# A change to a kernel

A Trainium2 kernel in raw Bass. Each change is traced through the code before it is run; then its result is given, and at the end why.

## The inputs

From the reference program:

~~~python
D_MODEL = 1024
BATCH = 1
SEQ = 256
DEPTH = 2
GRID_W = 64
NA_HEADS = 8
NA_HEAD_DIM = 64
NA_WIN_R = 8
NA_WIN_C = 16
NA_W = NA_HEADS * NA_HEAD_DIM
MLA_HEADS = 4
MLA_Q_RANK = 384
MLA_KV_RANK = 256
MLA_NOPE = 128
MLA_ROPE = 64
MLA_V = 128
MLA_QK = MLA_NOPE + MLA_ROPE
MLA_W = MLA_HEADS * MLA_V
GQA_HEADS = 8
GQA_KV_HEADS = 2
GQA_HEAD_DIM = 64
GQA_WINDOW = 128
GQA_Q_W = GQA_HEADS * GQA_HEAD_DIM
GQA_KV_W = GQA_KV_HEADS * GQA_HEAD_DIM
BLOCK = 128
N_BRANCH = 3
D_FF = 2816
CONV_W = 3
ROPE_THETA = 10000.0
EPS = 1e-6
NEG_INF = -1e30
IN_SPLITS = (3 * NA_W, MLA_Q_RANK, MLA_KV_RANK, MLA_ROPE, GQA_Q_W, 2 * GQA_KV_W, N_BRANCH * D_MODEL)
IN_W = 3 * NA_W + MLA_Q_RANK + MLA_KV_RANK + MLA_ROPE + GQA_Q_W + 2 * GQA_KV_W + N_BRANCH * D_MODEL
DEEPNORM_ALPHA = (2 * DEPTH) ** 0.25
DEEPNORM_BETA = (8 * DEPTH) ** -0.25
LN_EPS = 1e-5
ROPE_THETA_2 = 500000.0
ROPE_FRACTION = 4
RWKV_HEAD_DIM = 64
RWKV_DIM = D_MODEL // 2
RWKV_HEADS = RWKV_DIM // RWKV_HEAD_DIM
def setup_inputs(seed=0):
    out = dict(first_inputs(seed))
    for name, value in second_inputs(seed + 1).items():
        if name != "x":
            out[name + "_2"] = value
    return out
def setup_inputs(seed=0):
    import zlib
    import numpy as np
    out = dict(_drawn_inputs(seed))
    spreads = {}
    factors = {'b_gate': 8.0,
     'na_rpb': 3.345,
     'mla_qa_g': 8.0,
     'mla_kva_g': 6.646,
     'gqa_sink': 8.0,
     'ab_w_up_2': 8.0,
     'ab_a0_2': 8.0,
     'ab_k_k_2': 59.435,
     'ab_k_a_2': 23.604,
     'ab_lnx_g_2': 28.43,
     'ab_lnx_b_2': 26.437}
    for name, (base, spread) in spreads.items():
        noise = np.random.default_rng([zlib.crc32(name.encode()), seed]).standard_normal(out[name].shape)
        drawn = base * np.exp(spread * noise) if base else spread * noise
        out[name] = __import__('jax').numpy.asarray(drawn.astype(out[name].dtype))
    for name, factor in factors.items():
        out[name] = (out[name] * factor).astype(out[name].dtype)
    return out
~~~

## The kernel

This version passes the check below. Parts that the changes do not touch are left out, as marked.

~~~python
from contextlib import ExitStack
import numpy as np
import concourse.bass as bass
from concourse import mybir
F32 = mybir.dt.float32
F32R = mybir.dt.float32r
ALU = mybir.AluOpType
ACT = mybir.ActivationFunctionType
AX = mybir.AxisListType
P = 128
T = 256
D = 1024
# ... lines 13 to 17 left out
NRAW, NHI, NLO, AHEAD_HI, AHEAD_LO = 3, 4, 3, 3, 2
NSCR = 4
# ... lines 20 to 72 left out
    at, cols, n = {}, [], 0
    for name in names:
        at[name] = (n, c[name].shape[1])
        cols.append(c[name])
        n += c[name].shape[1]
    return at, np.ascontiguousarray(np.concatenate(cols, axis=1).astype(np.float32))
# ... lines 79 to 96 left out
    at, n = {}, 0
    for key, name, _ in param_list():
        w = -(-PARAM_LEN[name] // P)
        at[key] = n
# ... lines 101 to 104 left out
class Signals:
    def __init__(self, nc, stack, tag, table):
        self.nc, self.stack, self.tag, self.table = nc, stack, tag, table
        self.sems, self.count, self.named = {}, {}, {}
    def sem(self, name):
        if name not in self.sems:
            self.sems[name] = self.stack.enter_context(self.nc.semaphore(f"{self.tag}_{name}"))
        return self.sems[name]
    def up(self, name, *what, by=1):
        self.count[name] = self.count.get(name, 0) + by
        assert what not in self.named, what
        self.named[what] = (name, self.count[name])
        return self.sem(name)
    def same(self, what, as_):
        self.named[what] = self.named[as_]
    def at(self, *what):
        if self.table is None:
            return None, 0
        name, n = self.table[what]
        return self.sem(name), n
class Waits:
    def __init__(self, e):
        self.e, self.done, self.count, self.unit, self.scr = e, {}, {}, 0, {}
    def next(self, what):
        n = self.count.get(what, 0)
        self.count[what] = n + 1
        return n
    def wait_ge(self, sem, n):
        if n > 0 and n > self.done.get(sem.name, 0):
            self.done[sem.name] = n
            self.e.wait_ge(sem, n)
class Banks:
    def __init__(self, tiles, sig):
        self.tiles, self.sig = tiles, sig
        self.rings, self.at, self.of, self.back = {}, {}, {}, [0] * 8
        self.taken, self.takes = [0] * 8, 0
    def assign(self, **rings):
        self.rings, self.at = {k: sorted(r, key=lambda b: self.taken[b]) for k, r in rings.items()}, {k: 0 for k in rings}
    def take(self, w, key, ring="lin", readers=1):
        r = self.rings[ring]
        b = r[self.at[ring] % len(r)]
        self.at[ring] += 1
        self.takes += 1
        self.taken[b] = self.takes
        self.of[key] = b
        w.wait_ge(self.sig.sem(f"free{b}"), self.back[b])
        self.back[b] += readers
        self.sig.named[("free", key)] = (f"free{b}", self.back[b])
        return self.tiles[b]
    def full(self, key):
        return self.sig.up(f"full{self.of[key]}", "full", key)
    def tile(self, key):
        return self.tiles[self.of[key]]
    def free(self, key):
        return self.sig.sem(f"free{self.of[key]}")
class Job:
    def __init__(self, key, name, layer, rows, tiles, x, per_unit=None, kpart=None, xk=None, together=False, readers=1):
        self.key, self.name, self.layer, self.rows, self.tiles, self.x = key, name, layer, list(rows), tiles, x
        self.nk = len(self.rows)
        self.kpart = kpart or self.nk
        self.per_unit = per_unit or max(1, UNIT // (self.kpart * P))
        self.xk = xk or list(range(self.nk))
        self.together, self.readers = together, readers
class Split:
    def __init__(self, hi, lo, key, by_tokens=False):
        self.hi, self.lo, self.key, self.by_tokens = hi, lo, key, by_tokens
    def name(self, part, k, tb=1):
        return (self.key, part, k, tb) if self.by_tokens else (self.key, part, k)
def pieces(a, b):
    return [np.arange(c, c + P) for c in range(a, b, P)]
HALVES = [np.arange(0, HALF), np.arange(HALF, D)]
def program(nc, dram, places, before):
    tag = "a" if before is None else "b"
    top = ExitStack()
    sig = Signals(nc, top, tag, None if before is None else before["signals"])
    up, at = sig.up, sig.at
    at1, atA, atM, atW, atD, atP = places
    units, begun, unit_of, loads = [], {}, {}, {}
    names = [0]
    def sb(ctx, name, shape, dt=F32):
        names[0] += 1
        return ctx.enter_context(nc.sbuf_tensor(f"{tag}_{name}_{names[0]}", shape, dt))
    def ring(ctx, name, n, shape, dt=F32):
        return [sb(ctx, name, shape, dt) for _ in range(n)]
    banks = Banks([top.enter_context(nc.psum_tensor(f"{tag}_ps{b}", [P, 512], F32)) for b in range(8)], sig)
# ... lines 190 to 192 left out
    X = sb(top, "X", [P, 2, D])
    c1 = sb(top, "c1", [P, sum(w for _, w in at1.values())])
    H2 = sb(top, "H", [P, 8, 2, T], F32R)
    Hh, Hl = H2[:, :, 0, :], H2[:, :, 1, :]
    par = sb(top, "par", [P, atP[1]])
    nst = sb(top, "nst", [P, 16])
# ... lines 199 to 205 stand in the diff
    ALL, SOME, ATT = list(range(7)), [0, 1, 2], [3, 4, 5, 6]
    EVERY = list(range(8))
    def C(name, a=0, b=None):
        o, w = at1[name]
        return c1[:, o + a:o + (w if b is None else b)]
    def par_col(key, j=0):
        o = atP[0][key] + j
        return par[:, o:o + 1]
    ident, ones, half = C("ident"), C("ones"), C("half")
    eps_rms, eps_ln, eps_gn, zero = (C("eps", i, i + 1) for i in range(4))
    def unit_cols(u):
        return len(units[u][2]) * len(units[u][3])
    def weights_sp(e, w):
        off = 0
        for u in range(len(units)):
# ... lines 221 to 225 left out
            src = dram["w"][off:off + P * n].rearrange("(p n) -> p n", p=P)
            e.dma_start(raw[u % NRAW][:, 0:n], src).then_inc(up(f"w{u % NRAW}", "raw", u, by=16), 16)
            off += P * n
    def split_hi(e, w, u):
# ... lines 230 to 233 left out
        e.activation(whi[u % NHI][:, 0:n], raw[u % NRAW][:, 0:n], ACT.Copy).then_inc(up("w_hi", "whi", u))
    def split_lo(e, w, u):
        n = unit_cols(u)
        hi = whi[u % NHI][:, 0:n]
# ... lines 238 to 240 left out
        e.tensor_tensor(wlo[u % NLO][:, 0:n], raw[u % NRAW][:, 0:n], hi.bitcast(F32), ALU.subtract).then_inc(up("w_lo", "wlo", u))
    def ahead_act(e, w, job, j):
        for u in begun.get((job.key, j), []):
            while w.unit < min(u + AHEAD_HI + 1, len(units)):
                split_hi(e, w, w.unit)
                w.unit += 1
    def ahead_dve(e, w, job, j):
        for u in begun.get((job.key, j), []):
            while w.unit < min(u + AHEAD_LO + 1, len(units)):
                split_lo(e, w, w.unit)
                w.unit += 1
# ... lines 252 to 258 left out
        if job.key not in unit_of:
# ... lines 260 to 267 left out
        begun[(job.key, j)] = us
# ... lines 269 to 271 left out
    def three(e, w, job, out, u, q, k, c0, n, last, sem=None):
# ... lines 273 to 276 left out
        w.wait_ge(*at(*x.name("lo", kk)))
        e.matmul(out, wh, x.lo[:, kk, :], start=False, stop=False)
        ins = e.matmul(out, wl, x.hi[:, kk, :], start=False, stop=last)
        if sem is not None:
            ins.then_inc(sem)
    def tile_pe(e, w, job, j):
        if job.together and j == 1:
            return
        here = begin(job, j)
        if job.together and j == 0:
            (u, ks, _, ng), = here
            outs = [banks.take(w, (job.key, i), readers=job.readers)[:, 0:T] for i in range(ng)]
            w.wait_ge(*at("wlo", u))
            for k in ks:
                for i in range(ng):
                    three(e, w, job, outs[i], u, k, k, i * P, ng * P, k == job.nk - 1,
                          banks.full((job.key, i)) if k == job.nk - 1 else None)
            for i in range(1, ng):
                begin(job, i)
            sig.same(("unit", u), ("full", (job.key, ng - 1)))
            return
        out = banks.take(w, (job.key, j), readers=job.readers)[:, 0:T]
        for pi, (u, ks, gi, ng) in enumerate(here):
            w.wait_ge(*at("wlo", u))
            whole = pi == len(here) - 1
            for q, k in enumerate(ks):
                sem = None
                if q == len(ks) - 1:
                    sem = banks.full((job.key, j)) if whole else up("part", "unit", u)
                three(e, w, job, out, u, q, k, gi * P, ng * P, k == job.nk - 1, sem)
            if whole and gi == ng - 1:
                sig.same(("unit", u), ("full", (job.key, j)))
    def wide_pe(e, w, job, j):
        bank = banks.take(w, (job.key, j))
# ... lines 311 to 322 left out
    def row_blocks(job):
        units_ = [(j, pi) for j in range(len(job.tiles)) for pi in range(-(-job.nk // job.kpart))]
        early, late = units_[:-2], units_[-2:]
        return [(j, pi, tb) for j, pi in early for tb in range(2)] + [(j, pi, tb) for tb in range(2) for j, pi in late]
# ... lines 327 to 329 left out
    def row_pe(e, w, job, j, pi, tb, q0=0, q1=None, ring="lin"):
        u, ks, _, _ = begin(job, j)[pi]
        x, key, n = job.x, (job.key, j, tb), len(job.tiles[j])
        q1 = len(ks) if q1 is None else q1
        if pi == 0 and q0 == 0:
            banks.take(w, key, ring)
        out = banks.tile(key)[:, 0:n]
        w.wait_ge(*at("wlo", u))
        for q in range(q0, q1):
            k = ks[q]
            kk = job.xk[k]
            xh, xl = x.hi[:, kk, tb * P:tb * P + P], x.lo[:, kk, tb * P:tb * P + P]
            w.wait_ge(*at(*x.name("hi", kk, tb)))
            e.matmul(out, xh, part(u, n, q, 0, n, False), start=k == 0, stop=False)
            e.matmul(out, xh, part(u, n, q, 0, n, True), start=False, stop=False)
            w.wait_ge(*at(*x.name("lo", kk, tb)))
            ins = e.matmul(out, xl, part(u, n, q, 0, n, False), start=False, stop=k == job.nk - 1)
        if q1 < len(ks):
            return
        if k == job.nk - 1:
            ins.then_inc(banks.full(key))
            if tb == 1:
                sig.same(("unit", u), ("full", key))
        elif tb == 1:
            ins.then_inc(up("part", "unit", u))
# ... lines 355 to 364 left out
    def back_pe(e, w, rows_job, rows, job, j):
        bank = banks.take(w, (job.key, j))
        for tb in range(2):
            w.wait_ge(*at("free", (rows_job.key, 0, tb)))
            ins = e.transpose(bank[:, tb * P:tb * P + P], rows[:, tb, j * P:j * P + P], ident)
        ins.then_inc(banks.full((job.key, j)))
    def row_act(e, w, job, j, tb, dst):
        w.wait_ge(*at("full", (job.key, j, tb)))
        e.activation(dst, banks.tile((job.key, j, tb))[:, 0:len(job.tiles[j])], ACT.Copy).then_inc(banks.free((job.key, j, tb)))
    def ahead_to(e, w, split, n):
        while w.unit < min(n + 1, len(units)):
            split(e, w, w.unit)
# ... lines 377 to 454 stand in the diff
        w.wait_ge(*at("full", (job.key, j, tb)))
        if need is not None:
            w.wait_ge(*at(*need, tb))
        x, out = x_half(j, tb), banks.tile((job.key, j, tb))[:, :]
        if scale == 1.0:
            e.tensor_tensor(x, x, out, ALU.add).then_inc(banks.free((job.key, j, tb)))
        else:
            e.scalar_tensor_tensor(x, x, scale, out, ALU.mult, ALU.add).then_inc(banks.free((job.key, j, tb)))
    def rms_sum_act(e, w, key, j, tb, need):
        s = tst[:, tb, :]
        w.wait_ge(*at(*need))
        n = w.next("spare")
        if n:
            w.wait_ge(*at("spare", n - 1))
        e.activation(spare[:, :], x_half(j, tb), ACT.Square, accum_out=s[:, j:j + 1]).then_inc(up("sums", "spare", n))
        w.wait_ge(*at("spare", n))
        if j == 0:
            e.activation(s[:, 2:3], s[:, 0:1], ACT.Identity, bias=eps_rms, scale=1.0 / D).then_inc(up("sums", key, "sum0", tb))
        else:
            w.wait_ge(*at(key, "sum0", tb))
            e.activation(s[:, 3:4], s[:, 1:2], ACT.Sqrt, bias=s[:, 2:3], scale=1.0 / D).then_inc(up("x_root", key, "root", tb))
    def rms_diag_dve(e, w, key, tb):
        s = tst[:, tb, :]
        w.wait_ge(*at(key, "root", tb))
        e.reciprocal(s[:, 4:5], s[:, 3:4]).then_inc(up("x_rinv", key, "rinv", tb))
        w.wait_ge(*at(key, "rinv", tb))
        e.tensor_scalar(diag[:, tb, :], ident, s[:, 4:5], None, ALU.mult).then_inc(up("diag", key, "diag", tb))
    def ln_stats_dve(e, w, key, j, tb, need):
        w.wait_ge(*at(*need))
# ... lines 484 to 488 left out
    def ln_root_act(e, w, key, tb):
        s = tst[:, tb, :]
        w.wait_ge(*at(key, "mean", tb))
        e.activation(s[:, 3:4], s[:, 1:2], ACT.Sqrt, bias=eps_ln).then_inc(up("x_root", key, "root", tb))
    def ln_scale_dve(e, w, key, tb):
        s = tst[:, tb, :]
        w.wait_ge(*at(key, "root", tb))
        e.reciprocal(s[:, 4:5], s[:, 3:4]).then_inc(up("x_rinv", key, "rinv", tb))
        w.wait_ge(*at(key, "rinv", tb))
        e.scalar_tensor_tensor(s[:, 5:6], s[:, 0:1], -1.0, s[:, 4:5], ALU.mult, ALU.mult).then_inc(up("x_rinv", key, "offset", tb))
        e.tensor_scalar(x_half(0, tb), x_half(0, tb), s[:, 0:1], s[:, 4:5], ALU.subtract, ALU.mult).then_inc(up("x_n", key, "xn", 0, tb))
    def ln_scale_act(e, w, key, tb):
        s = tst[:, tb, :]
        w.wait_ge(*at(key, "offset", tb))
        e.activation(x_half(1, tb), x_half(1, tb), ACT.Identity, bias=s[:, 5:6], scale=s[:, 4:5]).then_inc(up("x_n_act", key, "xn", 1, tb))
# ... lines 504 to 520 left out
    def h_act(e, w, key, tb, first=False):
        for q in range(4):
# ... lines 523 to 525 left out
            e.activation(pair(Hh, q, tb), h_scr(q), ACT.Copy).then_inc(up("h_hi", key, "hi", 2 * q, tb))
            sig.same((key, "hi", 2 * q + 1, tb), (key, "hi", 2 * q, tb))
    def h_dve(e, w, key, gkey, bkey, tb, first=False):
        for n in range(5):
            if first and n == 3:
                ahead_to(e, w, split_lo, 0)
            if n < 4:
                bank = banks.tile(("xt", key, tb, n))
                if tb:
                    w.wait_ge(*at(key, "lo", 2 * n, 0))
# ... lines 536 to 544 left out
            if n:
                q = n - 1
                w.wait_ge(*at(key, "hi", 2 * q, tb))
                e.tensor_tensor(pair(Hl, q, tb), h_scr(q), pair(Hh, q, tb).bitcast(F32), ALU.subtract).then_inc(up("h_lo", key, "lo", 2 * q, tb))
# ... lines 549 to 554 left out
    def gains_pool(e, w, key, n, tb, plus):
# ... lines 556 to 558 left out
        if plus:
            w.wait_ge(*at(key, "gain", tb))
            e.tensor_tensor(x, x, gains[:, 1 if n else 0, :], ALU.add if n else ALU.mult).then_inc(up("x_ready", "x_ready", n, tb))
            return
        if n == 0:
            w.wait_ge(*at(key, "rinv", tb))
# ... lines 565 to 567 left out
        ins.then_inc(up("x_gain", key, "gain", tb))
    def result_dve(e, w, key, n, tb):
# ... lines 570 to 572 left out
        for j in range(2):
            e.scalar_tensor_tensor(x_half(j, tb), x_half(j, tb), s[:, 0:1], gains[:, 0, HALF * j:HALF * j + HALF], ALU.subtract, ALU.mult).then_inc(up("x_n", key, "xn", j, tb))
        w.wait_ge(*at(key, "root", tb))
# ... lines 576 to 589 left out
        for n, (j, tb) in enumerate(row_done(job)):
# ... lines 591 to 601 left out
    def end_dve(e, w, job, key, kind, gkey, bkey, scale, need=None):
        last = last_unit(job)
        for n, (j, tb) in enumerate(row_done(job)):
# ... lines 605 to 621 left out
    def rot_pe(e, w, job, j, tn):
        tile_pe(e, w, job, j)
        if job.together and j < 2:
            return
        if j:
            turn_pe(e, w, job, j - 1, tn)
# ... lines 628 to 632 left out
        bank = banks.take(w, ("perm", job.key, j))
# ... lines 634 to 649 left out
    def turn_dve(e, w, job, j, tn, place):
# ... lines 651 to 655 left out
        dst, scale = place(j)
# ... lines 657 to 661 left out
        e.tensor_tensor(dst, z, tmp, ALU.add).then_inc(up("rot", "turned", tn.key, n))
# ... lines 663 to 674 left out
    def four_pe(e, w, job, q, tn):
        n, four, _ = tn.group(job, q)
        bank = banks.take(w, ("perm", job.key, q))
# ... lines 678 to 680 left out
    def gather_act(e, w, job, j, tn, place):
        ahead_act(e, w, job, j)
        n, four, _ = tn.group(job, j // 4)
        dst, scale = place(j)
# ... lines 685 to 709 left out
        def __init__(self, key, heads, s_ring, t_ring, small, pairs=None):
# ... lines 711 to 730 left out
        for what in h["tables"]:
# ... lines 732 to 788 left out
    def scores_act(e, w, a, i):
# ... lines 790 to 792 left out
        for g in range(a.ng):
# ... lines 794 to 798 left out
            for qb in range(2):
                src = S if h["masks"] is not None else banks.tile((k, "s", i, g))
# ... lines 801 to 820 left out
        h, S = a.heads[i], a.buf(i, 0)
        bank = banks.take(w, (a.key, "t", i), "att")
# ... lines 823 to 837 left out
        bank = banks.take(w, (a.key, "v", i), "att")
        w.wait_ge(*at("free", (a.key, "t", i)))
        for what in h["vneeds"]:
# ... lines 841 to 846 left out
    def values_act(e, w, a, i):
        y, c = a.heads[i]["out"]
        w.wait_ge(*at(a.key, "weighed", i))
        e.activation(y.hi[:, c, :], banks.tile((a.key, "v", i))[:, 0:T], ACT.Copy).then_inc(up("y_hi", y.key, "hi", c))
    def values_dve(e, w, a, i):
        y, c = a.heads[i]["out"]
        w.wait_ge(*at(y.key, "hi", c))
        e.tensor_tensor(y.lo[:, c, :], banks.tile((a.key, "v", i))[:, 0:T], y.hi[:, c, :].bitcast(F32), ALU.subtract).then_inc(banks.free((a.key, "v", i)))
# ... lines 855 to 863 left out
        for i, ins in zip(two(n), last):
# ... lines 865 to 867 left out
        bank = banks.take(w, (a.key, "v", n), "att")
# ... lines 869 to 885 left out
    def pair_values_act(e, w, a, n):
        y, c, k, ps = pair_out(a, n)
        w.wait_ge(*at(a.key, "weighed", two(n)[1]))
        e.activation(y.hi[:, c:c + k, :], ps, ACT.Copy).then_inc(up("y_hi", y.key, "hi", c))
        for m in range(1, k):
            sig.same((y.key, "hi", c + m), (y.key, "hi", c))
    def pair_values_dve(e, w, a, n):
        y, c, k, ps = pair_out(a, n)
        w.wait_ge(*at(y.key, "hi", c))
        e.tensor_tensor(y.lo[:, c:c + k, :], ps, y.hi[:, c:c + k, :].bitcast(F32), ALU.subtract).then_inc(banks.free((a.key, "v", n)))
        for m in range(k):
            sig.same((y.key, "lo", c + m), ("free", (a.key, "v", n)))
    def pair_steps(n, fill, before_values, after_values):
        fill, steps = list(fill), []
# ... lines 900 to 937 left out
    class Mixer:
        def __init__(self, l):
            self.l = l
            H = Split(Hh, Hl, f"n1{l}", True)
            with ExitStack() as s1:
# ... lines 943 to 950 left out
                self.nsink = sb(s1, "nsink", [P, 8])
                self.gq, self.gk = sb(s1, "gq", [P, 4, T]), sb(s1, "gk", [P, T])
                self.gvt, self.gv, self.kp = sb(s1, "gvt", [P, T]), sb(s1, "gv", [P, 2, P]), sb(s1, "kp", [P, T])
                cqn = [sb(s1, "cqn", [P, 3, T], F32R) for _ in range(2)]
                ckn = [sb(s1, "ckn", [P, 2, T], F32R) for _ in range(2)]
                self.tn = Turning(f"mix{l}", s1, CA("cos1"), CA("sin1"), CA("perm1"), ("cA", l))
# ... lines 957 to 963 stand in the diff
                    self.qn, self.qp = sb(s2, "qn", [P, 4, T]), sb(s2, "qp", [P, 2, T])
                    self.kn, self.vm = sb(s2, "kn", [P, 4, T]), sb(s2, "vm", [P, 2, 512])
# ... lines 966 to 972 stand in the diff
                tiles.append(np.concatenate([np.arange(2240 + 64 * h, 2304 + 64 * h) for h in (c, c + 4)]))
            self.rot = Job(f"rot{l}", "w_in", l, range(8), tiles + pieces(2752, 2880), H)
            self.vg = Job(f"gq_v{l}", "w_in", l, range(8), pieces(2880, 3008), H)
            self.cqs, self.cks = Split(*cqn, f"cqn{l}"), Split(*ckn, f"ckn{l}")
            tiles = [np.concatenate([np.arange(192 * h + P, 192 * h + 192) for h in (2 * c, 2 * c + 1)]) for c in range(2)]
            self.uqr = Job(f"uqr{l}", "mla_w_uq", l, range(3), tiles, self.cqs, per_unit=2)
            self.uq = Job(f"uq{l}", "mla_w_uq", l, range(3), [np.arange(192 * h, 192 * h + P) for h in range(4)], self.cqs, per_unit=4)
            self.uk = Job(f"uk{l}", "mla_w_ukv", l, range(2), [np.arange(256 * h, 256 * h + P) for h in range(4)], self.cks, per_unit=4)
            vc = [np.concatenate([np.arange(256 * h + P, 256 * h + 256) for h in range(4)])]
# ... lines 982 to 1014 left out
            for h in range(4):
                heads.append(head(widths=[T, T], d=P,
                                  needs=[("free", (self.uq.key, h)), ("free", (self.uk.key, h)), ("rotated", self.uqr.key, h // 2), ("rotated", self.rot.key, 0)],
                                  v=lambda kb, h=h: self.vm[:, kb, P * h:P * h + P], vneeds=[("free", (self.uv.key, 0, tb)) for tb in range(2)],
                                  out=(self.ys[1], 2 * (h // 2), 2)))
            gm = CA("gmask")
            for c in range(4):
                pairs.append(halves(self.gq[:, c, :], self.gk))
                for g in range(2):
                    h = c + 4 * g
                    heads.append(head(masks=[[gm[:, 0:T], gm[:, T:2 * T]]], widths=[T, T], d=64, sink=self.nsink[:, h:h + 1],
# ... lines 1026 to 1032 stand in the diff
            self.second, fill = pair_steps(6, gates_brs(0) + gates_brs(1), 2, 3)
            self.rest = fill + gates_brs(2)
        def place(self, j):
            if j == 0:
                return self.kp[:, :], 1.0
            if j < 5:
                return self.gq[:, j - 1, :], -0.125
# ... lines 1040 to 1045 stand in the diff
            for j in range(4):
                tile_pe(e, w, self.q, j)
            for j in range(4):
                tile_pe(e, w, self.k, j)
            banks.assign(lin=SOME, att=ATT)
            for what, *i in self.first:
# ... lines 1052 to 1073 stand in the diff
                else:
                    bank = banks.take(w, ("gvt", self.l))
                    w.wait_ge(*at("free", (self.vg.key, 0)))
                    for tb in range(2):
                        ins = e.transpose(bank[:, tb * P:tb * P + P], self.gvt[:, tb * P:tb * P + P], ident)
                    ins.then_inc(banks.full(("gvt", self.l)))
            banks.assign(lin=ALL, att=ALL)
            for j in range(2):
                rot_pe(e, w, self.uqr, j, self.tn)
# ... lines 1083 to 1101 left out
        def act(self, e, w):
            l = self.l
            first_rows_act(e, w, self.v, self.V)
            for j in range(4):
                ahead_act(e, w, self.q, j)
                w.wait_ge(*at("full", (self.q.key, j)))
                e.mul(self.Q[:, j, :], banks.tile((self.q.key, j))[:, 0:T], 0.125).then_inc(banks.free((self.q.key, j)))
            for j in range(4):
                ahead_act(e, w, self.k, j)
            for what, *i in self.first:
# ... lines 1112 to 1133 stand in the diff
                    w.wait_ge(*at("full", (self.vg.key, 0)))
                    e.activation(self.gvt[:, :], banks.tile((self.vg.key, 0))[:, 0:T], ACT.Copy).then_inc(banks.free((self.vg.key, 0)))
                else:
                    w.wait_ge(*at("full", ("gvt", l)))
                    e.activation(self.gv[:, :, :], banks.tile(("gvt", l))[:, 0:T].rearrange("p (a c) -> p a c", a=2), ACT.Copy).then_inc(banks.free(("gvt", l)))
            for j in range(2):
                rot_act(e, w, self.uqr, j, self.tn)
            for j in range(4):
                ahead_act(e, w, self.uq, j)
# ... lines 1143 to 1157 left out
        def bias_sp(self, e, w, rq):
            l = self.l
            w.wait_ge(*at("full", ("xt", f"n1{l}", 1, 3)))
            src = dram["rpb"][l, :, :, 3 - rq:7 - rq, :].rearrange("p h r c -> p h (r c)")
            r2, qb = rq % 2, rq // 2
            e.dma_start(self.bias[64 * r2:64 * r2 + 64, :, qb, :], src).then_inc(up(f"ld_b{rq}", "rpb", l, rq, by=16), 16)
# ... lines 1164 to 1168 left out
        def branch_act(self, e, w, what, br, j):
            job = self.gates[br] if what == "gate" else self.brs[br]
            ahead_act(e, w, job, j)
            if what == "gate":
                i = 8 * br + j
                if i >= NSCR:
                    w.wait_ge(*at("gate_free", self.l, i - NSCR))
                w.wait_ge(*at("full", (job.key, j)))
                e.activation(scr[i % NSCR][:, :], banks.tile((job.key, j))[:, 0:T], ACT.Sigmoid, bias=par_col(f"b_gate{self.l}", i)).then_inc(banks.free((job.key, j)))
            elif br == 2:
                w.wait_ge(*at("gate_free", self.l, 16 + j))
                e.activation(self.y0[:, j, :], self.mg[:, j, :], ACT.Copy).then_inc(up("m_hi", self.merged.key, "hi", j))
        def dve(self, e, w):
            l = self.l
            ahead_dve(e, w, self.v, 0)
            for j in range(4):
                ahead_dve(e, w, self.q, j)
            for j in range(4):
                ahead_dve(e, w, self.k, j)
                w.wait_ge(*at("full", (self.k.key, j)))
                e.tensor_copy(self.K[:, j, :], banks.tile((self.k.key, j))[:, 0:T]).then_inc(banks.free((self.k.key, j)))
            for what, *i in self.first:
# ... lines 1191 to 1207 stand in the diff
                    turn_dve(e, w, self.rot, 5, self.tn, self.place)
            for j in range(2):
                rot_dve(e, w, self.uqr, j, self.tn, self.place_uq)
            turn_dve(e, w, self.uqr, 1, self.tn, self.place_uq)
            for j in range(4):
                ahead_dve(e, w, self.uq, j)
            for j in range(4):
                ahead_dve(e, w, self.uk, j)
# ... lines 1216 to 1226 left out
        def branch_dve(self, e, w, what, br, j):
# ... lines 1228 to 1235 left out
            if br == 0:
                e.tensor_tensor(m, g, out, ALU.mult).then_inc(banks.free((job.key, j)))
                sig.same(("gate_free", self.l, i), ("free", (job.key, j)))
                return
            e.tensor_tensor(g, g, out, ALU.mult).then_inc(banks.free((job.key, j)))
            if br == 2:
                w.wait_ge(*at(self.merged.key, "hi", j))
                e.tensor_tensor(self.y1[:, j, :], m, self.y0[:, j, :].bitcast(F32), ALU.subtract).then_inc(up("m_lo", self.merged.key, "lo", j))
        def pool(self, e, w):
            l = self.l
# ... lines 1246 to 1253 stand in the diff
                    w.wait_ge(*at("free", (self.brs[br].key, j)))
                    w.wait_ge(*at("gate_free", l, i - 8))
                    e.tensor_tensor(self.mg[:, j, :], self.mg[:, j, :], scr[i % NSCR][:, :], ALU.add).then_inc(up("merge", "gate_free", l, i))
    class Ffn:
        def __init__(self, l):
            self.l = l
# ... lines 1260 to 1264 left out
            tiles = []
# ... lines 1266 to 1282 left out
        def act(self, e, w):
            l, k = self.l, self.f.key
            first_rows_act(e, w, self.first, self.rows)
            for p in range(23):
                if p < 22:
                    m = self.order[p]
                    for g in range(2):
                        j, f = 2 * m + g, 22 * g + m
                        ahead_act(e, w, self.up_, j)
                        if p >= 4:
                            w.wait_ge(*at(k, "lo", self.order[p - 4]))
                        w.wait_ge(*at("full", (self.up_.key, j)))
                        e.activation(self.ab[p % 4][:, g, :], banks.tile((self.up_.key, j))[:, 0:T], ACT.Identity,
                                     bias=par_col(f"conv_b{l}", f), scale=par_col(f"conv1_{l}", f)).then_inc(up("conv", "conv", l, j))
                if p:
# ... lines 1298 to 1301 left out
                    e.activation(self.f.hi[:, m, :], A[:, 0, :], ACT.Copy).then_inc(up("f_hi", k, "hi", m))
            end_act(e, w, self.down, self.next[0], "rms")
        def dve(self, e, w):
            l = self.l
            ahead_dve(e, w, self.first, 0)
            for p in range(23):
                if p < 22:
                    m = self.order[p]
                    for g in range(2):
# ... lines 1311 to 1314 left out
                        e.scalar_tensor_tensor(A[:, 1:T], out[:, 0:T - 1], par_col(f"conv0_{l}", f), A[:, 1:T], ALU.mult, ALU.add).then_inc(up("conv_dve", "conv0", l, j))
                        w.wait_ge(*at("conv0", l, j))
                        e.scalar_tensor_tensor(A[:, 0:T - 1], out[:, 1:T], par_col(f"conv2_{l}", f), A[:, 0:T - 1], ALU.mult, ALU.add).then_inc(banks.free((self.up_.key, j)))
# ... lines 1318 to 1323 left out
        def pool(self, e, w):
            for p, m in enumerate(self.order):
                w.wait_ge(*at(self.f.key, "hi", m))
                e.tensor_tensor(self.f.lo[:, m, :], self.ab[p % 4][:, 0, :], self.f.hi[:, m, :].bitcast(F32), ALU.subtract).then_inc(up("f_lo", self.f.key, "lo", m))
    class Mlp:
# ... lines 1329 to 1349 left out
        def act(self, e, w):
            first_rows_act(e, w, self.first, self.rows)
            for p in range(len(self.order) + 1):
                if p < len(self.order):
                    j = self.order[p]
                    ahead_act(e, w, self.w1, j)
                    if j >= 4:
# ... lines 1357 to 1359 left out
                        e.activation(self.low[p % 4][:, :], banks.tile((self.w1.key, j))[:, T:2 * T], ACT.Copy).then_inc(up("low", "low", self.l, j))
                if p:
                    j = self.order[p - 1]
                    w.wait_ge(*at("squared", self.l, j))
                    e.activation(self.f.hi[:, j, :], self.r[(p - 1) % 4][:, :], ACT.Copy).then_inc(up("f_hi", self.f.key, "hi", j))
            gains_act(e, w, 2 + 2 * self.l)
            end_act(e, w, self.w2, *self.next[0:2])
        def dve(self, e, w):
            ahead_dve(e, w, self.first, 0)
            for p, j in enumerate(self.order):
                ahead_dve(e, w, self.w1, j)
                R = self.r[p % 4][:, :]
                if p >= 4:
                    w.wait_ge(*at(self.f.key, "lo", self.order[p - 4]))
# ... lines 1374 to 1390 left out
    class Rwkv:
        def __init__(self, key):
            H = Split(Hh, Hl, key, True)
# ... lines 1394 to 1405 left out
                    T_ring = [spare[:, 0:384], sb(s2, "T", [P, 384])]
# ... lines 1407 to 1417 left out
                    self.S, self.Gs, self.gst = sb(s3, "S", [P, 4, 64]), sb(s3, "Gs", [P, 4, 64]), sb(s3, "gst", [P, 2, 8])
# ... lines 1419 to 1564 left out
        def prep_act(self, e, w, s):
# ... lines 1566 to 1574 left out
            elif 1 <= s <= 4:
# ... lines 1576 to 1578 left out
                for c in ((0, 1), (2, 3))[(s - 1) % 2]:
                    key, dst, bias = (("lw", c), sg, "ab_w0_2") if s < 3 else (("la", c), aa, "ab_a0_2")
# ... lines 1581 to 1894 left out
        def scan_pe(self, e, w):
            BH, KH, AR, S = self.BH, self.KH, self.AR, self.S
# ... lines 1897 to 2049 left out
        def scan_dve(self, e, w):
            self.fence(w)
            XX, YY, NA, S, SF = self.XX, self.YY, self.NA, self.S, self.SF
# ... lines 2053 to 2058 left out
                    ins = e.tensor_tensor(XX[:, par, tbk, :, :], banks.tile(("tn", par))[:, T * tbk:T * tbk + T].rearrange("p (g i) -> p g i", g=4), wide("lev0", 4), ALU.mult)
# ... lines 2060 to 2136 left out
    class Dilated:
        def __init__(self, key):
            H = Split(Hh, Hl, key, True)
            with ExitStack() as s1:
# ... lines 2141 to 2147 left out
                self.qk = [Job(f"diqk{hg}", "c_w_in_2", 0, range(8), [np.arange(D * g + P * h, D * g + P * h + P) for h in range(4 * hg, 4 * hg + 4) for g in range(4)],
                               H, together=hg == 0) for hg in range(2)]
# ... lines 2150 to 2152 left out
            self.v = [Job(f"div{hg}", "c_w_in_2", 0, range(8), [np.arange(4 * D + 512 * hg, 4 * D + 512 * hg + 512)],
                          H, per_unit=1, kpart=4) for hg in range(2)]
            self.out = [Job(f"dio{hg}", "c_w_out_2", 0, range(4 * hg, 4 * hg + 4), HALVES, self.y, per_unit=1, xk=list(range(4 * hg, 4 * hg + 4))) for hg in range(2)]
            heads = []
            for h8 in range(8):
                hg, h = h8 // 4, h8 % 4
                Q, K, V = self.sets[hg]
# ... lines 2160 to 2167 left out
            fill = [("qk", (0, j)) for j in range(16)] + [("v", (0,)), ("qend", (0,)), ("v", (1,))]
# ... lines 2169 to 2189 left out
        def place(self, hg):
            def at_(j):
                Q, K, _ = self.sets[hg]
# ... lines 2193 to 2280 left out
        banks.assign(lin=ALL, att=ALL)
# ... lines 2282 to 2295 left out
        for tb in range(2):
# ... lines 2297 to 2312 left out
        for tb in range(2):
# ... lines 2314 to 2349 left out
        for tb in range(2):
# ... lines 2351 to 2353 left out
        for tb in range(2):
# ... lines 2355 to 2376 left out
    return np.concatenate(parts, axis=1).reshape(-1)
def lay_params(inputs):
    cols = []
    for key, name, idx in param_list():
# ... lines 2381 to 2387 left out
    return np.ascontiguousarray(np.concatenate(cols, axis=1))
# ... lines 2389 to 2401 left out
def kernel(**inputs):
# ... lines 2403 to 2419 left out
    first = program(scratch, tensors(scratch, 1 << 27), places, None)
# ... lines 2421 to 2435 left out
~~~

## The check

Each version is built for the chip and then run in the instruction-level simulator with its race detector on. The run must end, and the outputs must be finite and agree with the reference within bounds. A version can fail by a data race, a semaphore race, a deadlock, NaN or inf, wrong values, a read of memory that it has not written, or a refusal by the build. The simulator fills memory that was never written with NaN and refuses most reads of bytes that still belong to an earlier tile.

## Change 1, to the kernel above

~~~diff
--- before.py
+++ after.py
@@ -199,7 +199,6 @@
     tst = sb(top, "tst", [P, 2, 20])
     diag = sb(top, "diag", [P, 2, P])
     spare = sb(top, "spare", [P, HALF])
-    sqs = [spare[:, 0:T], spare[:, T:2 * T]]
     scrs = sb(top, "scr", [P, NSCR * T])
     scr = [scrs[:, i * T:i * T + T] for i in range(NSCR)]
     STAT, WARM = 7, 16
@@ -377,78 +376,6 @@
             w.unit += 1
     def last_unit(job):
         return begun[(job.key, len(job.tiles) - 1)][-1]
-    def square_act(e, w, src):
-        i = w.next("sq")
-        if i >= 2:
-            w.wait_ge(*at("stat", i - 2))
-        e.activation(sqs[i % 2], src, ACT.Square).then_inc(up("sq", "sq", i))
-    def stat_pe(e, w, src, k, n, values):
-        if k == 0:
-            s = w.next("sums")
-            if s:
-                w.wait_ge(*at("stat_read", s - 1))
-        i = w.next("sq")
-        w.wait_ge(*at("sq", i))
-        out = banks.tiles[STAT]
-        kinds = [(0, src), (2, sqs[i % 2])] if values else [(2, sqs[i % 2])]
-        first = k == 0
-        for c, x in kinds:
-            for tb in range(2):
-                ins = e.matmul(out[:, c + tb:c + tb + 1], x[:, tb * P:tb * P + P], ones[:, 0:1], start=first, stop=k == n - 1 and c + tb == 3)
-                first = False
-        ins.then_inc(up("stat", "stat", i))
-        if k == n - 1:
-            sig.same(("stats", w.count["sums"] - 1), ("stat", i))
-    def spread_pe(e, w, c, key, need):
-        bank = banks.take(w, key)
-        w.wait_ge(*need)
-        for tb in range(2):
-            ins = e.matmul(bank[:, tb * P:tb * P + P], nst[:, c + tb:c + tb + 1].broadcast_to([P, P]), ident, start=True, stop=True)
-        ins.then_inc(banks.full(key))
-    def root_act(e, w, n):
-        i = w.next("norm")
-        w.wait_ge(*at("stats", i))
-        e.activation(nst[:, 0:2], banks.tiles[STAT][:, 2:4], ACT.Sqrt, bias=eps_rms, scale=1.0 / (n * P)).then_inc(up("root", "root", i))
-        sig.same(("stat_read", i), ("root", i))
-    def root_dve(e, w):
-        i = w.next("norm")
-        w.wait_ge(*at("root", i))
-        e.reciprocal(nst[:, 2:4], nst[:, 0:2]).then_inc(up("rinv", "rinv", i))
-    def rms_pe(e, w):
-        i = w.next("norm")
-        spread_pe(e, w, 2, ("spread", i), at("rinv", i))
-    def rms_dve(e, w, src, n, gkey, lo, hi, key, keep=None):
-        i = w.count["norm"] - 1
-        w.wait_ge(*at("full", ("spread", i)))
-        root = banks.tile(("spread", i))[:, 0:T]
-        for m in range(n + 1):
-            if m < n:
-                d = scr[m % NSCR][:, :] if keep is None else keep[:, m, :]
-                if keep is None:
-                    if m % NSCR in w.scr:
-                        w.wait_ge(*at(*w.scr[m % NSCR]))
-                    w.scr[m % NSCR] = (key, "lo", m)
-                ins = e.scalar_tensor_tensor(d, src[:, m, :], par_col(gkey, m), root, ALU.mult, ALU.mult)
-                if m < n - 1:
-                    ins.then_inc(up("normed", key, "d", m))
-                else:
-                    ins.then_inc(banks.free(("spread", i)))
-                    sig.same((key, "d", m), ("free", ("spread", i)))
-            if m % 2:
-                k = m - 1
-                d = scr[k % NSCR][:, :] if keep is None else keep[:, k, :]
-                w.wait_ge(*at(key, "hi", k))
-                e.tensor_tensor(lo[:, k, :], d, hi[:, k, :].bitcast(F32), ALU.subtract).then_inc(up("h_lo", key, "lo", k))
-    def rms_act(e, w, n, hi, key, keep=None):
-        for k in range(n):
-            d = scr[k % NSCR][:, :] if keep is None else keep[:, k, :]
-            w.wait_ge(*at(key, "d", k))
-            e.activation(hi[:, k, :], d, ACT.Copy).then_inc(up("h_hi", key, "hi", k))
-    def rms_pool(e, w, n, lo, hi, key, keep=None):
-        for k in range(1, n, 2):
-            d = scr[k % NSCR][:, :] if keep is None else keep[:, k, :]
-            w.wait_ge(*at(key, "hi", k))
-            e.tensor_tensor(lo[:, k, :], d, hi[:, k, :].bitcast(F32), ALU.subtract).then_inc(up("h_lo_pool", key, "lo", k))
     def x_half(j, tb):
         return X[:, tb, HALF * j:HALF * j + HALF]
     def res_dve(e, w, job, j, tb, scale, need=None):
@@ -957,7 +884,7 @@
                 with ExitStack() as s2:
                     self.bias = sb(s2, "bias", [P, 8, 2, T])
                     self.Q, self.K, self.V = sb(s2, "naQ", [P, 4, T]), sb(s2, "naK", [P, 4, T]), sb(s2, "naV", [P, 2, 512])
-                    self.cq, self.ck = sb(s2, "cq", [P, 3, T]), sb(s2, "ck", [P, 2, T])
+                    self.zl = sb(s2, "zl", [P, 2, 640])
                 with ExitStack() as s2:
                     self.y1, self.y2 = sb(s2, "y1", [P, 8, T], F32R), sb(s2, "y2", [P, 8, T], F32R)
                     self.mg = sb(s2, "mg", [P, 8, T])
@@ -966,7 +893,8 @@
             self.q = Job(f"na_q{l}", "w_in", l, range(8), pieces(0, 512), H, together=True)
             self.k = Job(f"na_k{l}", "w_in", l, range(8), pieces(512, 1024), H)
             self.v = Job(f"na_v{l}", "w_in", l, range(8), [np.arange(1024, 1536)], H, per_unit=1, kpart=4)
-            self.lat = Job(f"lat{l}", "w_in", l, range(8), pieces(1536, 2176), H)
+            self.lat = [Job(f"cq{l}", "w_in", l, range(8), [np.arange(1536, 1920)], H, per_unit=1, kpart=4),
+                        Job(f"ck{l}", "w_in", l, range(8), [np.arange(1920, 2176)], H, per_unit=1)]
             kr = np.arange(2176, 2240)
             tiles = [np.concatenate([kr, kr])]
             for c in range(4):
@@ -1026,7 +954,8 @@
                                       needs=[("rotated", self.rot.key, 1 + c), ("rotated", self.rot.key, 5)], tables=[("cA", l), ("nsink", l)],
                                       v=lambda kb, g=g: self.gv[:, kb, 64 * g:64 * g + 64], vneeds=[("free", ("gvt", l))], out=(self.ys[2], c, 1)))
             self.mg_heads = Attn(f"mg{l}", heads, S_ring, T_ring, small, pairs)
-            fill = [("lat", j) for j in range(5)] + [("latk",)] + [("rot", j) for j in range(6)] + [("vg",), ("vg_turn",)]
+            fill = [("lat", c, pi, tb) for c in range(2) for _, pi, tb in row_blocks(self.lat[c])]
+            fill += [("rot", 0), ("rot", 1), ("latents",)] + [("rot", j) for j in range(2, 6)] + [("vg",), ("vg_turn",)]
             self.first, fill = pair_steps(4, fill, 1, 2)
             self.first += fill
             gates_brs = lambda br: [(w, br, j + d) for j in range(0, 8, 2) for w in ("gate", "br") for d in range(2)]
@@ -1040,6 +969,75 @@
             return self.gk[:, :], 1.0
         def place_uq(self, j):
             return self.qp[:, j, :], -(192.0 ** -0.5)
+        LATENTS = [(0, (0, 1)), (0, (2,)), (1, (0, 1))]
+        def lat_ahead(self, e, w, split, ahead, c, pi, tb):
+            u = begun[(self.lat[c].key, 0)]
+            if c == 1 or (pi, tb) == (0, 0):
+                ahead_to(e, w, split, u[0] + ahead)
+            elif (pi, tb) == (1, 1):
+                ahead_to(e, w, split, u[1] + ahead)
+        def lat_rows(self, c, tb):
+            return self.zl[:, tb, 384 * c:384 + 256 * c]
+        def lat_sum_act(self, e, w, c, tb):
+            l, key = self.l, (self.lat[c].key, 0, tb)
+            n = w.next("spare")
+            if n:
+                w.wait_ge(*at("spare", n - 1))
+            w.wait_ge(*at("full", key))
+            width = len(self.lat[c].tiles[0])
+            e.activation(spare[:, 0:width], banks.tile(key)[:, 0:width], ACT.Square, accum_out=nst[:, 2 * c + tb:2 * c + tb + 1]).then_inc(up("sums", "spare", n))
+            sig.same(("lat_sum", l, c, tb), ("spare", n))
+        def lat_root_act(self, e, w):
+            l = self.l
+            for c in range(2):
+                for tb in range(2):
+                    w.wait_ge(*at("lat_sum", l, c, tb))
+                width = len(self.lat[c].tiles[0])
+                e.activation(nst[:, 4 + 2 * c:6 + 2 * c], nst[:, 2 * c:2 * c + 2], ACT.Sqrt, bias=eps_rms, scale=1.0 / width).then_inc(up("lat_root", "lat_root", l, c))
+        def lat_copy_dve(self, e, w, c, tb):
+            key = (self.lat[c].key, 0, tb)
+            w.wait_ge(*at("full", key))
+            w.wait_ge(*at("lat_sum", self.l, c, tb))
+            e.tensor_copy(self.lat_rows(c, tb), banks.tile(key)[:, 0:len(self.lat[c].tiles[0])]).then_inc(banks.free(key))
+        def lat_scale_dve(self, e, w):
+            l = self.l
+            w.wait_ge(*at("lat_root", l, 0))
+            w.wait_ge(*at("lat_root", l, 1))
+            e.reciprocal(nst[:, 8:12], nst[:, 4:8]).then_inc(up("lat_rinv", "lat_rinv", l))
+            w.wait_ge(*at("lat_rinv", l))
+            for c in range(2):
+                for tb in range(2):
+                    w.wait_ge(*at("free", (self.lat[c].key, 0, tb)))
+                    z = self.lat_rows(c, tb)
+                    e.tensor_scalar(z, z, nst[:, 8 + 2 * c + tb:9 + 2 * c + tb], None, ALU.mult).then_inc(up("lat_n", "lat_n", l, c, tb))
+        def latents_pe(self, e, w):
+            for n, (c, fs) in enumerate(self.LATENTS):
+                bank = banks.take(w, ("latents", self.l, n))
+                for tb in range(2):
+                    w.wait_ge(*at("lat_n", self.l, c, tb))
+                for g, f in enumerate(fs):
+                    for tb in range(2):
+                        ins = e.transpose(bank[:, g * T + tb * P:g * T + tb * P + P], self.lat_rows(c, tb)[:, f * P:f * P + P], ident)
+                ins.then_inc(banks.full(("latents", self.l, n)))
+        def latents_act(self, e, w):
+            for n, (c, fs) in enumerate(self.LATENTS):
+                x, gain = (self.cqs, "mla_qa_g") if c == 0 else (self.cks, "mla_kva_g")
+                w.wait_ge(*at("full", ("latents", self.l, n)))
+                for g, f in enumerate(fs):
+                    e.activation(x.hi[:, f, :], banks.tile(("latents", self.l, n))[:, g * T:g * T + T], ACT.Identity,
+                                 bias=zero, scale=par_col(f"{gain}{self.l}", f)).then_inc(up("h_hi", x.key, "hi", f))
+        def latents_dve(self, e, w):
+            for n, (c, fs) in enumerate(self.LATENTS):
+                x, gain, key = (self.cqs, "mla_qa_g", ("latents", self.l, n)) if c == 0 else (self.cks, "mla_kva_g", ("latents", self.l, n))
+                for g, f in enumerate(fs):
+                    w.wait_ge(*at(x.key, "hi", f))
+                    ins = e.scalar_tensor_tensor(x.lo[:, f, :], banks.tile(key)[:, g * T:g * T + T], par_col(f"{gain}{self.l}", f),
+                                                 x.hi[:, f, :].bitcast(F32), ALU.mult, ALU.subtract)
+                    if f != fs[-1]:
+                        ins.then_inc(up("h_lo", x.key, "lo", f))
+                    else:
+                        ins.then_inc(banks.free(key))
+                        sig.same((x.key, "lo", f), ("free", key))
         def pe(self, e, w):
             banks.assign(lin=ALL, att=ALL)
             first_rows_pe(e, w, self.v, f"n1{self.l}", "rms")
@@ -1052,22 +1050,12 @@
                 if what in ("scores", "turns", "weights", "values"):
                     pair_pe(e, w, self.na, what, *i)
                 elif what == "lat":
-                    j, = i
-                    tile_pe(e, w, self.lat, j)
-                    if j == 2:
-                        for k in range(3):
-                            stat_pe(e, w, self.cq[:, k, :], k, 3, False)
-                    if j == 3:
-                        rms_pe(e, w)
-                    if j == 4:
-                        stat_pe(e, w, self.ck[:, 0, :], 0, 2, False)
-                elif what == "latk":
-                    stat_pe(e, w, self.ck[:, 1, :], 1, 2, False)
+                    c, pi, tb = i
+                    row_pe(e, w, self.lat[c], 0, pi, tb)
+                elif what == "latents":
+                    self.latents_pe(e, w)
                 elif what == "rot":
-                    j, = i
-                    if j == 0:
-                        rms_pe(e, w)
-                    rot_pe(e, w, self.rot, j, self.tn)
+                    rot_pe(e, w, self.rot, *i, self.tn)
                 elif what == "vg":
                     tile_pe(e, w, self.vg, 0)
                     turn_pe(e, w, self.rot, 5, self.tn)
@@ -1112,22 +1100,15 @@
                 if what in ("scores", "turns", "weights", "values"):
                     pair_act(e, w, self.na, what, *i)
                 elif what == "lat":
-                    j, = i
-                    ahead_act(e, w, self.lat, j)
-                    dst = self.cq[:, j, :] if j < 3 else self.ck[:, j - 3, :]
-                    w.wait_ge(*at("full", (self.lat.key, j)))
-                    e.activation(dst, banks.tile((self.lat.key, j))[:, 0:T], ACT.Copy).then_inc(banks.free((self.lat.key, j)))
-                    w.wait_ge(*at("free", (self.lat.key, j)))
-                    square_act(e, w, dst)
-                    if j == 2:
-                        root_act(e, w, 3)
-                    if j == 3:
-                        rms_act(e, w, 3, self.cqs.hi, self.cqs.key)
-                elif what == "latk":
-                    root_act(e, w, 2)
+                    c, pi, tb = i
+                    self.lat_ahead(e, w, split_hi, AHEAD_HI, *i)
+                    if pi == len(begun[(self.lat[c].key, 0)]) - 1:
+                        self.lat_sum_act(e, w, c, tb)
+                        if c == 1 and tb == 1:
+                            self.lat_root_act(e, w)
+                elif what == "latents":
+                    self.latents_act(e, w)
                 elif what == "rot":
-                    if i[0] == 0:
-                        rms_act(e, w, 2, self.cks.hi, self.cks.key)
                     rot_act(e, w, self.rot, *i, self.tn)
                 elif what == "vg":
                     ahead_act(e, w, self.vg, 0)
@@ -1191,17 +1172,15 @@
                 if what in ("scores", "turns", "weights", "values"):
                     pair_dve(e, w, self.na, what, *i)
                 elif what == "lat":
-                    j, = i
-                    ahead_dve(e, w, self.lat, j)
-                    if j == 2:
-                        root_dve(e, w)
-                    if j == 3:
-                        rms_dve(e, w, self.cq, 3, f"mla_qa_g{l}", self.cqs.lo, self.cqs.hi, self.cqs.key)
-                elif what == "latk":
-                    root_dve(e, w)
+                    c, pi, tb = i
+                    self.lat_ahead(e, w, split_lo, AHEAD_LO, *i)
+                    if pi == len(begun[(self.lat[c].key, 0)]) - 1:
+                        self.lat_copy_dve(e, w, c, tb)
+                elif what == "latents":
+                    self.latents_dve(e, w)
                 elif what == "rot":
                     if i[0] == 0:
-                        rms_dve(e, w, self.ck, 2, f"mla_kva_g{l}", self.cks.lo, self.cks.hi, self.cks.key)
+                        self.lat_scale_dve(e, w)
                     rot_dve(e, w, self.rot, *i, self.tn, self.place)
                 elif what == "vg":
                     ahead_dve(e, w, self.vg, 0)
@@ -1246,8 +1225,6 @@
             w.wait_ge(*at("full", ("xt", f"n1{l}", 1, 3)))
             o_s = atP[0][f"sink{l}"]
             e.tensor_scalar(self.nsink[:, :], par[:, o_s:o_s + 8], -1.0, None, ALU.mult).then_inc(up("zeros", "nsink", l))
-            rms_pool(e, w, 3, self.cqs.lo, self.cqs.hi, self.cqs.key)
-            rms_pool(e, w, 2, self.cks.lo, self.cks.hi, self.cks.key)
             for what, br, j in [s for s in self.second + self.rest if s[0] == "br"]:
                 if br:
                     i = 8 * br + j
~~~

### Trace

1. Hunks in order.
- `sqs` (two halves of `spare`) goes.
- The square, stat, spread and rms helpers go, with their semaphores, their use of bank `STAT` and their use of `scr`.
- `cq` and `ck` become `zl` [P, 2, 640].
- `lat` becomes two row jobs, 384 and 256 columns wide.
- The fill list gets 6 `lat` steps, `rot` 0 and 1, `latents`, `rot` 2 to 5, then `vg`.
- New methods touch `nst` columns 0 to 11, `spare`, `zl`, `cqs`, `cks`, three `latents` banks, and the semaphores `lat_root`, `lat_rinv`, `lat_n`.
- The `pe`, `act` and `dve` branches follow.
- `pool` loses `rms_pool`.

2. Space and lifetime. `zl` is 2·640·4 = 5120 B; `cq` plus `ck` was 3072 + 2048 = 5120 B, so no growth. Behind `bias` 16 KiB and `Q`, `K`, `V` 4 KiB each, `zl` starts about 28 KiB into its stack. As far as the printed lines show, that overlaps the later `qp` and `kn`. Could those be written while PE still reads `zl`? They come from `uqr` and `uk` products that PE issues after all latents transposes. The Trainium skill states that matmuls start and complete in program order, and a transpose is a matmul, so a later PE completion covers the reads. Closed.

3. Step lists. `row_blocks(lat[0])`: nk 8, kpart 4, units (0,0),(0,1), both late, giving (pi,tb) = (0,0),(1,0),(0,1),(1,1). `row_blocks(lat[1])`: one unit, giving (0,0),(0,1). The tuples are `("lat", c, pi, tb)` and all three engines unpack three values. The last-unit test `pi == len(begun[...]) - 1` is pi 1 for c=0 and pi 0 for c=1, so each (c,tb) gets one sum and one copy.

4. Weight rings, with u0, u0+1 for `lat[0]` and u0+2 for `lat[1]`. At (0,0,0) ACT goes to u0+3 and DVE to u0+2. With NHI=4 and NLO=3 both need unit u0-1, which the preceding `k` job has finished. PE's (1,0) needs wlo u0+1, already queued. At (0,1,1) the targets are u0+4 and u0+3, reusing u0. Its release is `up("part", "unit", u)` at (pi 0, tb 1), one `lat` step before. At c=1 the targets u0+5 and u0+4 reuse u0+1, released through the full of (`lat[0]`,0,1). No engine waits for its own later step. Unit widths are 4·384 = 1536 and 8·256 = 2048, against 4·512 = 2048 for `v`. `begun` is indexed directly, as `last_unit` does for ACT and DVE; PE's `row_pe` calls `begin`.

5. Bank ring during this phase is `SOME`, three banks. Takes, by ring slot: lat 0,1,2,0; rot0 1; rot1 2; perm0 0; latents 1,2,0. The fourth lat take needs the first freed, which DVE does at (0,1,0). The third latents take needs perm0 freed, a DVE duty of the turn for j=0. `rot_dve`'s body is not printed; this order is the same as for the existing rotations. DVE runs `lat_scale_dve` at `rot` 0, before the `latents` step, after ACT's `lat_root_act` at (1,0,1). `latents_pe` therefore has its `lat_n`. No cycle.

6. Sums. ACT squares the bank into `spare[:, 0:width]`, waiting for the previous `("spare", n-1)`, with `accum_out` columns 2c+tb = 0 to 3. `lat_root_act` waits for both `lat_sum` names before reading 0:2 or 2:4 on its own engine, which closes the same-engine read after write. Roots go to 4:6 and 6:8; reciprocal 4:8 to 8:12 waits for both. The scalar reads at 8+2c+tb wait for `lat_rinv`. The divisors 384 and 256 equal the old n·P.

7. Bank sharing at the copy. `lat_copy_dve` waits for full and for `lat_sum`, so ACT's read has ended before DVE's starts, and DVE's completion alone frees the bank. The in-place scale waits for `("free", (key, 0, tb))`, the copy's own completion. Both halves are written before the transposes.

8. Latents values. Each transpose is fp32, 128×128, from `lat_rows(c, tb)[:, f*P:...]` to column g·T + tb·P; two features fill 512 columns, one bank. A transpose resets bits only and nothing accumulates here. ACT writes hi = gain·x with bias `zero`; DVE writes x·gain − hi, with one PSUM tensor and one SBUF tensor as inputs, which VectorE permits. The gain column f matches the feature on partitions. Names hi and lo 0 to 2 and 0 to 1 are all made, once each; `x.name` for these splits has no tb.

9. Do ACT and DVE meet in a latents bank? ACT issues f=0 (columns 0:256) and then f=1 (columns 256:512) with nothing between. DVE's wait for f=0 is only `at(x.key, "hi", f)`, so its read of 0:256 can run during ACT's read of 256:512, same bank and quadrants. The Trainium skill says that on silicon even read against read in one bank and quadrant raises `PSUM_COLLISION`. No printed line orders those two reads. This happens for n=0 and n=2. The accesses are both reads and touch disjoint bytes, so there is no byte race and no wrong value by data flow. Whether the simulator's detector reports a read pair is not shown; a bank rule that counts reads would fail here. This stays open.

10. Bank release for latents: the DVE instruction on `fs[-1]` waits for the last hi, so both ACT reads have ended before free is raised. PE cannot overwrite early.

11. Removed waits. `pool` used to wait through the hi signals. Its next work waits for `("free", (brs, j))` and `gate_free`, which come later anyway. `scr`'s first gate writes (i < 4) have no `gate_free` wait; `scr`'s last printed user is then `h_scr`, read by DVE for `Hl`. The gate product needs every H lo, so its full covers those reads. `sqs` and bank `STAT` have no remaining printed reader.

12. Second layer. `nst` 4:8 is rewritten by ACT after a whole layer of dependencies that pass through the DVE reciprocal; `cqs` and `cks` likewise after their PE consumers. `zl` is written only after the new H has been multiplied.

13. Weighing. Unit release, banks, names, operands and arithmetic all close. The riskiest new access is DVE's first lo read beside ACT's second hi read in one latents bank. For data, `w.wait_ge(*at(x.key, "hi", f))` closes it; as a bank conflict it remains possible, though both sides only read. The forecast is a pass, with a reported bank conflict as the leading alternative.

Verdict before the run: it passes the check (chance of passing: 72 in 100).

### Result

The version failed with a data race.

~~~text
PsumBankConflict: PSUM bank conflict (core 0): DVE READ(b_ps1) and the earlier Activation READ(b_ps1) both use PSUM bank 1, partitions 0-31, and nothing orders them: the earlier instruction is Activation instruction #64 and engine DVE is only synchronized with Activation instructions through #63.
Prior Instruction I-12564 : ACT Activation out=[dt.float32r@b_cqn_36_set+256:[[768, 128], [1, 256]]] in=[dt.float32@b_ps1_set+256:[[512, 128], [1, 256]], dt.float32@b_c1_12_set+387:[[388, 128], [1, 1]], dt.float32@b_par_14_set+33:[[573, 128], [1, 1]], 0] func=ActivationFunctionType.Identity  update:S[b_h_hi]++1
Current Instruction I-15245 : DVE TensorScalarPtr wait:S[b_h_hi]>=9 out=[dt.float32r@b_cqn_37_set:[[768, 128], [1, 256]]] in=[dt.float32@b_ps1_set:[[512, 128], [1, 256]], dt.float32@b_par_14_set+32:[[573, 128], [1, 1]], dt.float32@b_cqn_36_set:[[768, 128], [1, 256]]] op0=AluOpType.mult reverse0=False op1=AluOpType.subtract reverse1=False apply_transpose=False is_tensor_scalar_addr=False is_scalar_tensor_tensor=True is_tensor_tensor_scan=False negate_second_output=False  update:S[b_h_lo]++1
~~~

## Trying a fix

Step 9 found this fault. ACT I-12564 is the feature 1 hi read of `b_ps1`, Activation #64; DVE I-15245 is the feature 0 lo read, which waits only for `b_h_hi` 9, hence #63. DVE must wait for the group's last hi.

~~~diff
--- before.py
+++ after.py
@@ -1031,5 +1031,5 @@
                 x, gain, key = (self.cqs, "mla_qa_g", ("latents", self.l, n)) if c == 0 else (self.cks, "mla_kva_g", ("latents", self.l, n))
                 for g, f in enumerate(fs):
-                    w.wait_ge(*at(x.key, "hi", f))
+                    w.wait_ge(*at(x.key, "hi", fs[-1]))
                     ins = e.scalar_tensor_tensor(x.lo[:, f, :], banks.tile(key)[:, g * T:g * T + T], par_col(f"{gain}{self.l}", f),
                                                  x.hi[:, f, :].bitcast(F32), ALU.mult, ALU.subtract)
~~~

ACT raises `h_hi` once per feature, in order, so the name for `fs[-1]` covers every ACT read of that latents bank before DVE's first read. It covers n=0 and n=2; n=1 has one feature and is unchanged. ACT issues all these reads without waiting for any lo, so no cycle arises. Counts, names and space stay as they were. The remaining risk is a second fault in the new row path that this one hid; a pass is likely. Chance of passing: 90 in 100.

The patched version passed the check.

The run confirms that the fault is gone and that no other stood behind it in this check; the patched version was not run on a chip. The patch cures the fault: DVE's first lo read now waits for the last hi of its group. It gives up only the overlap of that read with ACT's second read at n=0 and n=2.

## Why change 1 failed

The rule comes from both the message and the Trainium skill's PSUM page: two engines may not use one bank and quadrant unordered, read against read and disjoint columns included. Before the change ACT alone read each `lat` bank, and hi and lo were formed from SBUF. A chip would be exposed too: the page reports `PSUM_COLLISION` and mostly wrong data for colliding reads. No chip run is shown.

The trace in hindsight. Step 9 found the exact pair, quoted the deciding wait, and cited the rule that read against read collides. It then left the matter open, because nothing showed whether the detector reports a read pair, and step 13 turned that into a pass. Step 13's claim that the banks close is false: the latents banks of n=0 and n=2 did not. The check's list does not name PSUM bank conflicts, but the cited rule exempts neither reads nor disjoint columns.

The printed code pointed the same way: `lat_copy_dve` waits for `("lat_sum", self.l, c, tb)` besides full, although DVE needs no result of that sum, which keeps its read of the bank behind ACT's.

Step 9's "no wrong value by data flow" is misleading for a chip, since colliding readers mostly get wrong data. Step 10 is right but covers only the release to PE, not the first DVE read. The ring and row-block counts of steps 3 to 5 hold on recount. The trace named no second fault, and the run of the patched version showed none.

To carry over. When one PSUM bank holds several pieces that one engine reads in turn and a second engine follows piece by piece, check that every pair of their accesses to the same bank and quadrant is ordered one way or the other, even if both only read disjoint columns. Where the first engine runs through its pieces without waiting for the second, as here, the second engine's first access must wait for the first engine's last.
